# A change to a kernel

A Trainium2 kernel in Tile. Each change is traced through the code before it is run; then its result is given, and at the end why.

## The inputs

From the reference program:

~~~python
D_MODEL = 2048
BATCH = 1
SEQ = 1024
DEPTH = 1
GRID_W = 64
PLE_DIM = 256
D_ATTN = 1024
N_HEADS = 8
N_KV_HEADS = 2
HEAD_DIM = D_ATTN // N_HEADS
ROPE_THETA = 10000.0
Q_BLOCK = 128
D_SSM = 1024
SSM_GROUP = 16
N_SSM_GROUPS = D_SSM // SSM_GROUP
SSM_STATE = 64
DT_MIN = 0.001
DT_MAX = 0.1
D_MIX = D_ATTN + D_SSM
D_KV = N_KV_HEADS * HEAD_DIM
IN_SPLITS = (D_ATTN, D_KV, D_KV, D_ATTN, D_SSM, D_SSM)
D_IN = sum(IN_SPLITS)
EPS = 1e-6
kernel_name = "hybrid_gqa_axialrope_bis5_block"
~~~

The reference program's inputs, by name, type and shape:

~~~text
x: float32 [1, 1024, 2048]
p: float32 [1, 1, 1024, 256]
norm_mix: float32 [1, 2048]
w_in: float32 [1, 2048, 4608]
q_norm: float32 [1, 128]
k_norm: float32 [1, 128]
ssm_a_re: float32 [1, 2, 64, 64]
ssm_a_im: float32 [1, 2, 64, 64]
ssm_log_dt: float32 [1, 2, 64]
ssm_b_re: float32 [1, 2, 64, 64, 16]
ssm_b_im: float32 [1, 2, 64, 64, 16]
ssm_c_re: float32 [1, 2, 64, 16, 64]
ssm_c_im: float32 [1, 2, 64, 16, 64]
ssm_d: float32 [1, 1024]
w_glu: float32 [1, 1024, 2048]
b_glu: float32 [1, 2048]
w_out: float32 [1, 2048, 2048]
norm_ple: float32 [1, 2048]
w_ple_gate: float32 [1, 2048, 2048]
w_ple_proj: float32 [1, 256, 2048]
norm_final: float32 [2048]
~~~

## The kernel

This version passes the check below. Parts that the changes do not touch are left out, as marked.

~~~python
import math
from contextlib import ExitStack
import concourse.bass as bass
import concourse.tile as tile
from concourse import mybir
from concourse.masks import make_identity
from concourse._compat import with_exitstack
F32 = mybir.dt.float32
F32R = mybir.dt.float32r
I32 = mybir.dt.int32
ALU = mybir.AluOpType
AF = mybir.ActivationFunctionType
AX = mybir.AxisListType
SEQ = 1024
DM = 2048
KD = 16
HD = 128
NH = 8
NKV = 2
REP = NH // NKV
NG = 64
T = 8
C = 128
EPS = 1e-6
MAGIC = 12582912.0
LN2_HI = 0.693145751953125
LN2_LO = math.log(2.0) - LN2_HI
PI1 = 3.140625
PI2 = 0.0009670257568359375
PI3 = math.pi - PI1 - PI2
NPRM = 57
P_ER, P_EI, P_WR, P_WI, P_WN, P_RC, P_RS, P_CR, P_CI, P_RHO = 0, 8, 16, 24, 32, 40, 47, 54, 55, 56
def ssm_params(nc, pool, are, aim, ldt, sgn, prm):
    v = nc.gpsimd
    count = [0]
    def new():
        count[0] += 1
        return pool.tile([128, NG], F32, name=f"sp{count[0]}", tag="sp", bufs=40)
    def tt(a, b, op, out=None):
        out = new() if out is None else out
        v.tensor_tensor(out, a, b, op)
        return out
    def mul(a, b, out=None):
        return tt(a, b, ALU.mult, out)
    def ts(a, s1, op0, s2=None, op1=None, out=None):
        out = new() if out is None else out
        if s2 is None:
            v.tensor_scalar(out, a, s1, None, op0)
        else:
            v.tensor_scalar(out, a, s1, s2, op0, op1)
        return out
    def stt(a, s, b, op0, op1, out=None):
        return tt(ts(a, s, op0), b, op1, out)
    def rnd(a):
        return ts(ts(a, MAGIC, ALU.add), -MAGIC, ALU.add)
    def horner(x, coefs):
        acc = ts(x, coefs[-1], ALU.mult)
        for c in coefs[-2::-1]:
            acc = stt(acc, c, x, ALU.add, ALU.mult)
        return acc
    def pow2(n):
        t = ts(n, 127.0, ALU.add, 8388608.0, ALU.mult)
        i = pool.tile([128, NG], I32, name=f"spi{count[0]}", tag="spi", bufs=3)
        v.tensor_copy(i, t)
        return i.bitcast(F32)
    def exp_parts(x):
        n = rnd(ts(x, 1.0 / math.log(2.0), ALU.mult))
        r = stt(n, -LN2_HI, x, ALU.mult, ALU.add)
        r = stt(n, -LN2_LO, r, ALU.mult, ALU.add)
        p = horner(r, [1.0 / math.factorial(k) for k in range(1, 9)])
        n1 = ts(n, -126.0, ALU.max, 127.0, ALU.min)
        n2 = ts(tt(n, n1, ALU.subtract), -126.0, ALU.max, 127.0, ALU.min)
        return p, pow2(n1), pow2(n2)
    def cmul(a, b):
        re = tt(mul(a[0], b[0]), mul(a[1], b[1]), ALU.subtract)
        im = tt(mul(a[0], b[1]), mul(a[1], b[0]), ALU.add)
        return re, im
    x = ts(ldt, -250.0, ALU.max, 150.0, ALU.min)
    yield
    p, f1, f2 = exp_parts(x)
    yield
    dt = mul(stt(p, 1.0, f1, ALU.add, ALU.mult), f2)
    lre = ts(are, -1e-4, ALU.min)
    xa = ts(mul(lre, dt), -250.0, ALU.max)
    yield
    p, f1, f2 = exp_parts(xa)
    yield
    f = mul(f1, f2)
    em1 = tt(mul(f, p), ts(f, -1.0, ALU.add), ALU.add)
    rho = ts(em1, 1.0, ALU.add)
    yield
    th = mul(aim, dt)
    k = rnd(ts(th, 1.0 / math.pi, ALU.mult))
    r = stt(k, -PI1, th, ALU.mult, ALU.add)
    r = stt(k, -PI2, r, ALU.mult, ALU.add)
    r = stt(k, -PI3, r, ALU.mult, ALU.add)
    yield
    half = ts(k, 0.5, ALU.mult)
    d = tt(half, rnd(half), ALU.subtract)
    sg1 = stt(d, -8.0, d, ALU.mult, ALU.mult)
    sg = ts(sg1, 1.0, ALU.add)
    yield
    w = mul(r, r)
    q = horner(w, [(-1.0) ** j / math.factorial(2 * j + 1) for j in range(1, 7)])
    sn = mul(stt(q, 1.0, r, ALU.add, ALU.mult), sg)
    yield
    cm = horner(w, [(-1.0) ** j / math.factorial(2 * j) for j in range(1, 8)])
    cm1 = tt(mul(cm, sg), sg1, ALU.add)
    cs = ts(cm1, 1.0, ALU.add)
    yield
    l1 = tt(mul(em1, cs), cm1, ALU.add)
    li = mul(rho, sn)
    lr = mul(rho, cs)
    den = tt(mul(lre, lre), mul(aim, aim), ALU.add)
    rden = new()
    nc.vector.reciprocal(rden, den)
    yield
    def col(j):
        return prm[:, :, j]
    mul(tt(mul(l1, lre), mul(li, aim), ALU.add), rden, col(P_CR))
    mul(tt(mul(li, lre), mul(l1, aim), ALU.subtract), rden, col(P_CI))
    yield
    rho2 = mul(rho, rho)
    rho4 = mul(rho2, rho2)
    mul(rho4, rho4, col(P_RHO))
    ph = (cs, sn)
    for _ in range(3):
        ph = cmul(ph, ph)
        yield
    conj = (ph[0], ts(ph[1], -1.0, ALU.mult))
    rot = (ph[0], ts(ph[1], sgn, ALU.mult))
    for j in range(7):
        yield
        v.tensor_copy(col(P_RC + j), rot[0])
        v.tensor_copy(col(P_RS + j), rot[1])
        if j < 6:
            rot = cmul(rot, rot)
    lam = (lr, li)
    one = new()
    v.memset(one, 1.0)
    zero = new()
    v.memset(zero, 0.0)
    e = (one, zero)
    fw, bw = slice(0, 64), slice(64, 128)
    for n in range(T + 1):
        yield
        if n < T:
            for part, t in ((fw, T - 1 - n), (bw, n)):
                v.tensor_copy(prm[part, :, P_WR + t], e[0][part])
                v.tensor_copy(prm[part, :, P_WI + t], e[1][part])
                ts(e[1][part], -1.0, ALU.mult, out=prm[part, :, P_WN + t])
        if n > 0:
            g = cmul(e, conj)
            yield
            for part, t in ((fw, T - n), (bw, n - 1)):
                v.tensor_copy(prm[part, :, P_ER + t], g[0][part])
                v.tensor_copy(prm[part, :, P_EI + t], g[1][part])
        if n < T:
            e = cmul(e, lam) if n else lam
class Kernel:
    NBIG = 33
    BUFS = {
        "W": 2, "tab": 1, "E": 1, "WT": 1, "r1": 1, "r2": 1, "vr": 1, "z": 1,
        "tz": 2, "tq": 1, "ta": 1, "tb": 1, "tc": 1,
    }
    XRAW = ("tz", "tz", "tq", "ta", "tb", "tc")
    CYCLE = ("W", "W", "tab", "E", "WT", "r1", "r2", "vr", "z")
    W_DMA, W_SPLIT = 4, 2
    SSM_PERIOD = 13
    def __init__(self, ctx, tc, ins, out):
        self.tc, self.nc, self.ctx = tc, tc.nc, ctx
        self.i, self.out = ins, out
        def pool(name, **kw):
            return ctx.enter_context(tc.tile_pool(name=name, **kw))
        self.const = pool("const", bufs=1)
        self.big = pool("big", bufs=self.NBIG)
        self.wp = pool("wp", bufs=4)
        self.sm = pool("sm", bufs=1)
        self.ps = pool("ps", bufs=1, space=bass.MemoryType.PSUM)
        self.dr = pool("dr", bufs=1, space=bass.MemoryType.DRAM)
        self.ncyc = 0
        self.bgs = []
    def bg(self, gen):
        self.bgs.append(gen)
    def tick(self):
        for g in list(self.bgs):
            try:
                next(g)
            except StopIteration:
                self.bgs.remove(g)
    def drain(self):
        while self.bgs:
            self.tick()
    def b4(self, name, shape=(128, SEQ), dt=F32):
        return self.big.tile(list(shape), dt, name=name, tag="big")
    def t2k(self, tag, shape=(128, 512), dt=F32):
        pool = self.sm if tag in self.XRAW else self.sp
        return pool.tile(list(shape), dt, name=tag, tag=tag, bufs=self.BUFS[tag])
    def cyc(self, tags=CYCLE):
        self.ncyc += 1
        return self.t2k(tags[(self.ncyc - 1) % len(tags)])
    def psA(self, name):
        return self.ps.tile([128, SEQ], F32, name=name, tag="A", bufs=2)
    def psC(self, name, shape=(128, 512)):
        return self.ps.tile(list(shape), F32, name=name, tag="C", bufs=4)
    @staticmethod
    def half(h):
        return slice(512 * h, 512 * h + 512)
    def split(self, H, L, src, scale=None):
        nc = self.nc
        if scale is None:
            nc.scalar.copy(H, src)
            nc.vector.tensor_tensor(L, src, H.bitcast(F32), ALU.subtract)
        else:
            nc.scalar.activation(H, src, AF.Copy, scale=scale)
            nc.vector.scalar_tensor_tensor(L, src, scale, H.bitcast(F32), ALU.mult, ALU.subtract)
    def rsqrt(self, ss, n, width, out):
        nc = self.nc
        v, r, t = (self.t2k(tag)[:, :width] for tag in ("ta", "tb", "tc"))
        nc.vector.tensor_scalar(v, ss, 1.0 / n, EPS, ALU.mult, ALU.add)
        nc.scalar.activation(r, v, AF.Sqrt)
        nc.vector.reciprocal(r, r)
        nc.vector.tensor_tensor(t, r, r, ALU.mult)
        nc.vector.tensor_tensor(t, t, v, ALU.mult)
        nc.vector.tensor_scalar(t, t, -0.5, 1.5, ALU.mult, ALU.add)
        nc.vector.tensor_tensor(out, r, t, ALU.mult)
    def w_plan(self):
        q = []
        def tile_(w, nk):
            q.extend((w[:, 128 * j : 128 * min(j + 4, nk)], min(4, nk - j)) for j in range(0, nk, 4))
        w_in = self.i["w_in"]
        first = self.order[:2]
        for j in range(4):
            for kind, n in first:
                q.append((w_in[self.COL[kind] + n, :, self.half(j)], 4))
        for kind, n in self.order[2:]:
            tile_(w_in[self.COL[kind] + n], KD)
        for _ in range(2):
# ... lines 239 to 249 left out
    def w_dma(self):
        src, k = self.wq[len(self.w_raw)]
        raw = self.wp.tile([128, 512], F32, name="wraw", tag="wraw", bufs=3)
        self.nc.sync.dma_start(raw[:, : k * 128], src)
        self.w_raw.append(raw)
    def w_split(self):
        n = len(self.w_hl)
        k = self.wq[n][1]
        H = self.wp.tile([128, 4, 128], F32R, name="wH", tag="wH", bufs=4)
        L = self.wp.tile([128, 4, 128], F32R, name="wL", tag="wL", bufs=4)
        self.split(H[:, :k], L[:, :k], self.w_raw[n].rearrange("p (k m) -> p k m", m=128)[:, :k])
        self.w_raw[n] = None
        self.w_hl.append((H, L))
    def w_next(self):
        n = self.wi
        while len(self.w_raw) < min(n + self.W_DMA + 1, len(self.wq)):
            while len(self.w_hl) < len(self.w_raw) - 2:
                self.w_split()
            self.w_dma()
        while len(self.w_hl) < min(n + self.W_SPLIT + 1, len(self.wq)):
            self.w_split()
        self.wi += 1
        r = self.w_hl[n]
        self.w_hl[n] = None
        return r
    def consts(self):
        nc, c = self.nc, self.const
        self.vec = c.tile([128, 80], F32, name="vec")
        nc.sync.dma_start(self.vec, self.i["vec"])
        self.g_mix = self.vec[:, 0:16]
        self.g_ple = self.vec[:, 16:32]
        self.g_fin = self.vec[:, 32:48]
        self.b_glu = self.vec[:, 48:64]
        self.g_q = self.vec[:, 64:65]
        self.g_k = self.vec[:, 65:66]
        self.ident = c.tile([128, 128], F32, name="ident")
        make_identity(nc, self.ident)
        self.ones = c.tile([128, 128], F32, name="ones")
        nc.gpsimd.memset(self.ones, 1.0)
        self.mask = c.tile([128, C], F32, name="mask")
        nc.gpsimd.memset(self.mask, 1.0)
        nc.gpsimd.memset(self.mask[0:64, 0:1], 0.0)
        nc.gpsimd.memset(self.mask[64:128, C - 1 : C], 0.0)
        self.dT = c.tile([64, NG], F32, name="dT")
        self.rope_t = c.tile([128, 2, 64], F32, name="rope_t")
        self.Bm = []
        for j in range(2):
            t = c.tile([128, 2, 2, 48], F32, name=f"Bm{j}")
            nc.gpsimd.memset(t, 0.0)
            self.Bm.append(t)
        self.rq = c.tile([128, NH * T], F32, name="rq")
        self.rqs = c.tile([128, NH * T], F32, name="rqs")
        self.xsq = c.tile([128, SEQ], F32, name="xsq")
    def scratch(self):
        def d(name, shape=(128, SEQ)):
            return self.dr.tile(list(shape), F32, name=name)
        self.d_u = [d(f"d_u{n}", (T, 128, C)) for n in range(8)]
        self.d_y = [d(f"d_y{n}", (T, 128, C)) for n in range(8)]
        self.d_ga = [d(f"d_ga{n}") for n in range(8)]
        self.d_gs = [d(f"d_gs{n}") for n in range(8)]
        self.d_q = [d(f"d_q{n}") for n in range(NH)]
        self.d_k = [d(f"d_k{n}") for n in range(NKV)]
        self.d_v = [d(f"d_v{n}") for n in range(NKV)]
        self.d_o = [d(f"d_o{n}") for n in range(NH)]
        self.d_h = [[d(f"d_h{f}_{n}", (128, 512)) for n in range(KD)] for f in range(2)]
        self.d_prm = d("d_prm", (128, NG, NPRM))
    def x_dma(self, k):
        if k >= KD:
            return
        for h in range(2):
            xt = self.xp.tile([128, 512], F32, name="xraw", tag="xraw", bufs=10)
            self.nc.sync.dma_start(xt, self.i["xT"][k][:, self.half(h)])
            self.xraw.append(xt)
    def x_split(self, k):
        nc = self.nc
        H = self.b4(f"hH{k}", dt=F32R)
        L = self.b4(f"hL{k}", dt=F32R)
        self.hH.append(H)
        self.hL.append(L)
        for h in range(2):
            s = self.half(h)
            xt = self.xraw.pop(0)
            self.split(H[:, s], L[:, s], xt, self.g_mix[:, k : k + 1])
            if k == 0:
                nc.scalar.activation(self.xsq[:, s], xt, AF.Square)
            else:
                sq = self.xp.tile([128, 512], F32, name="xq", tag="xq", bufs=4)
                eng = nc.vector if h else nc.gpsimd
                if h:
                    nc.scalar.activation(sq, xt, AF.Square)
                else:
                    nc.gpsimd.tensor_tensor(sq, xt, xt, ALU.mult)
                eng.tensor_tensor(self.xsq[:, s], self.xsq[:, s], sq, ALU.add)
    def x_rstd(self):
        nc = self.nc
        pcs = [self.psC("xss") for _ in range(2)]
        for h in range(2):
            nc.tensor.matmul(pcs[h], self.ones, self.xsq[:, self.half(h)], start=True, stop=True)
        for h in range(2):
            self.rsqrt(pcs[h], DM, 512, self.xsq[:, self.half(h)])
        self.rstd = self.xsq
    def mm_k(self, ps, w, kk, k):
        nc = self.nc
        H, L = w
        rH, rL = self.hH[k], self.hL[k]
        for h in range(2):
            s = self.half(h)
            nc.tensor.matmul(ps[h], H[:, kk, :], rH[:, s], start=(k == 0), stop=False)
            nc.tensor.matmul(ps[h], H[:, kk, :], rL[:, s], start=False, stop=False)
        for h in range(2):
            nc.tensor.matmul(ps[h], L[:, kk, :], rH[:, self.half(h)], start=False, stop=(k == KD - 1))
    def psA2(self, name):
        t = self.psA(name)
        return [t[:, 0:512], t[:, 512:1024]]
    def inproj(self, kind, n, ps=None):
        ps = self.psA2(f"z{kind}{n}") if ps is None else ps
        for k in range(KD):
            if k % 4 == 0:
                w = self.w_next()
            self.mm_k(ps, w, k % 4, k)
            self.tick()
        self.bg(getattr(self, "fin_" + kind)(n, ps))
    def evac(self, ps, h):
        z = self.t2k("tz")
        self.nc.vector.tensor_tensor(z, ps[h], self.rstd[:, self.half(h)], ALU.mult)
        return z, self.half(h)
    def fin_u(self, j, ps):
        for h in range(2):
            z, s = self.evac(ps, h)
            yield
            self.nc.sync.dma_start(
                self.d_u[j][4 * h : 4 * h + 4].rearrange("t f c -> f t c"), z.rearrange("p (t c) -> p t c", t=4)
            )
    def fin_gate(self, dst, ps):
        for h in range(2):
            z, s = self.evac(ps, h)
            self.nc.scalar.activation(z, z, AF.Silu)
            yield
            yield
            self.nc.sync.dma_start(dst[:, s], z)
    def fin_ga(self, j, ps):
        return self.fin_gate(self.d_ga[j], ps)
    def fin_gs(self, j, ps):
        return self.fin_gate(self.d_gs[j], ps)
    def fin_v(self, j, ps):
        nc = self.nc
        for h in range(2):
            z, s = self.evac(ps, h)
            yield
            pc = self.psC("vtr")
            for b in range(4):
                nc.tensor.transpose(pc[:, 128 * b : 128 * b + 128], z[:, 128 * b : 128 * b + 128], self.ident)
            o = self.t2k("tq")
            nc.scalar.copy(o, pc)
            yield
            nc.sync.dma_start(self.d_v[j][:, s], o)
    def rope_ap(self, which, p, h):
        n = p.stop - p.start
        if p.start < 64:
            return self.rope_t[p, which, 0:16][:, None, :, None].to_broadcast((n, 4, 16, 8))
        a = self.rope_t[p, which, 32 * h : 32 * h + 32].rearrange("p (t j) -> p t j", t=4)
        return a[:, :, None, :].to_broadcast((n, 4, 16, 8))
    def rope(self, z, g, dst, h):
        nc = self.nc
        def v4(a):
            return a.rearrange("p (t b j) -> p t b j", t=4, j=8)
        nc.vector.tensor_scalar(z, z, g, None, ALU.mult)
        t2 = self.t2k("ta")
        for a in range(4):
            b = a ^ 1
            nc.sync.dma_start(t2[32 * b : 32 * b + 32], z[32 * a : 32 * a + 32])
        yield
        yield
        yield
        for p in (slice(0, 64), slice(64, 128)):
            nc.vector.tensor_tensor(v4(t2[p]), v4(t2[p]), self.rope_ap(1, p, h), ALU.mult)
        for p in (slice(0, 64), slice(64, 128)):
            nc.vector.tensor_tensor(v4(z[p]), v4(z[p]), self.rope_ap(0, p, h), ALU.mult)
        nc.vector.tensor_tensor(z, z, t2, ALU.add)
        yield
        yield
        nc.sync.dma_start(dst, z)
    def fin_q(self, j, ps):
        nc = self.nc
        for h in range(2):
            z, s = self.evac(ps, h)
            sq = self.t2k("tq")
            nc.scalar.activation(sq, z, AF.Square)
            yield
            yield
            pc = self.psC("qss")
            for b in range(4):
                nc.tensor.matmul(
                    pc[:, b : b + 1], sq[:, 128 * b : 128 * b + 128], self.ones[:, 0:1], start=True, stop=True
                )
            nc.vector.tensor_copy(self.rq[:, T * j + 4 * h : T * j + 4 * h + 4], pc[:, 0:4])
            yield from self.rope(z, self.g_q, self.d_q[j][:, s], h)
        if j == NH - 1:
            self.rsqrt(self.rq, HD, NH * T, self.rqs)
            nc.vector.tensor_scalar(self.rqs, self.rqs, HD ** -0.5, None, ALU.mult)
            nc.vector.tensor_scalar(self.rq, self.rqs, -1.0, None, ALU.mult)
    def fin_k(self, j, ps):
        nc = self.nc
        for h in range(2):
            z, s = self.evac(ps, h)
            sq = self.t2k("tq")
            nc.scalar.activation(sq, z, AF.Square)
            yield
            yield
            pc = self.psC("kss")
            nc.tensor.matmul(pc, self.ones, sq, start=True, stop=True)
            self.rsqrt(pc, HD, 512, sq)
            nc.vector.tensor_tensor(z, z, sq, ALU.mult)
            yield
            yield from self.rope(z, self.g_k, self.d_k[j][:, s], h)
    def params(self, pool):
        nc = self.nc
        src = {}
        for k in ("a_re", "a_im", "ldt"):
            src[k] = pool.tile([128, NG], F32, name=k)
            nc.sync.dma_start(src[k], self.i[k])
        nc.sync.dma_start(self.dT[32:48], self.i["dT"])
        nc.sync.dma_start(self.rope_t, self.i["rope"])
        sgn = pool.tile([128, 1], F32, name="sgn")
        nc.gpsimd.memset(sgn[0:64], 1.0)
        nc.gpsimd.memset(sgn[64:128], -1.0)
        prm = pool.tile([128, NG, NPRM], F32, name="prm")
        yield from ssm_params(nc, pool, src["a_re"], src["a_im"], src["ldt"], sgn, prm)
        nc.sync.dma_start(self.d_prm, prm)
    def ssm_load(self, b):
        sm, nc = self.sp, self.nc
        pb = sm.tile([128, 2, NPRM], F32, name="pb", tag="pb", bufs=2)
        nc.sync.dma_start(pb, self.d_prm[:, 2 * b : 2 * b + 2, :])
        bc = sm.tile([128, 2, 4, 16], F32, name="bc", tag="bc", bufs=2)
        nc.sync.dma_start(bc, self.i["bc"][:, 2 * b : 2 * b + 2])
        return pb, bc
    def ssm_outer(self, dst, xr, xi, pb, cols):
        gp, sm = self.nc.gpsimd, self.sp
        sh = (128, 2, T, 16)
        m1 = sm.tile([128, 2, T, 16], F32, name="m1", tag="p1", bufs=1)
        m2 = sm.tile([128, 2, T, 16], F32, name="m2", tag="p2", bufs=1)
        def wide(a):
            return a[:, :, None, :].to_broadcast(sh)
        def pw(j):
            return pb[:, :, j : j + T][:, :, :, None].to_broadcast(sh)
        for ri, (ja, jb, op) in enumerate(cols):
            gp.tensor_tensor(m1, wide(xr), pw(ja), ALU.mult)
            gp.tensor_tensor(m2, wide(xi), pw(jb), ALU.mult)
            gp.tensor_tensor(dst[:, ri].rearrange("p g (t h) -> p g t h", t=T), m1, m2, op)
    def ssm_E(self, b, pb, bc):
        sm, gp = self.sp, self.nc.gpsimd
        m1 = sm.tile([128, 2, 16], F32, name="m1", tag="p1", bufs=1)
        m2 = sm.tile([128, 2, 16], F32, name="m2", tag="p2", bufs=1)
        bb = sm.tile([128, 2, 2, 16], F32, name="bb", tag="bb", bufs=1)
        cr, ci = (pb[:, :, j : j + 1].to_broadcast((128, 2, 16)) for j in (P_CR, P_CI))
        for ri, (x, y, op) in enumerate(((cr, ci, ALU.subtract), (ci, cr, ALU.add))):
            gp.tensor_tensor(m1, bc[:, :, 0], x, ALU.mult)
            gp.tensor_tensor(m2, bc[:, :, 1], y, ALU.mult)
# ... lines 508 to 511 left out
        E = self.t2k("E", (128, 2, 2, 128))
        self.ssm_outer(E, bb[:, 0], bb[:, 1], pb, ((P_ER, P_EI, ALU.subtract), (P_EI, P_ER, ALU.add)))
        return E
    def ssm_W(self, b, pb, bc):
        sm, gp = self.sp, self.nc.gpsimd
        W = self.t2k("W", (128, 2, 2, 128))
        self.ssm_outer(W, bc[:, :, 2], bc[:, :, 3], pb, ((P_WR, P_WI, ALU.subtract), (P_WN, P_WR, ALU.subtract)))
        dd = sm.tile([64, 2, 16], F32, name="dd", tag="dd", bufs=1)
        gp.tensor_tensor(
            dd[32:48],
            self.ident[32:48, 32:48][:, None, :].to_broadcast((16, 2, 16)),
            self.dT[32:48, 2 * b : 2 * b + 2][:, :, None].to_broadcast((16, 2, 16)),
            ALU.mult,
        )
        tab = self.t2k("tab", (128, 2, 2, C))
        gp.memset(tab[:, 0, :, 0:1], 1.0)
        gp.memset(tab[:, 1, :, 0:1], 0.0)
        t1 = sm.tile([128, 2, 2, C // 2], F32, name="tb1", tag="p1", bufs=1)
        t2 = sm.tile([128, 2, 2, C // 2], F32, name="tb2", tag="p2", bufs=1)
        for j in range(7):
# ... lines 532 to 534 left out
            rs = pb[:, :, P_RS + j][:, None, :, None].to_broadcast(sh)
            a, c_, s_ = tab[:, :, :, 0:n], t1[:, :, :, 0:n], t2[:, :, :, 0:n]
            gp.tensor_tensor(c_, a, rc, ALU.mult)
            gp.tensor_tensor(s_, a, rs, ALU.mult)
            gp.tensor_tensor(tab[:, 0, :, n : 2 * n], c_[:, 0], s_[:, 1], ALU.subtract)
            gp.tensor_tensor(tab[:, 1, :, n : 2 * n], c_[:, 1], s_[:, 0], ALU.add)
        d0 = sm.tile([128, 2, C], F32, name="d0", tag="d0", bufs=1)
# ... lines 542 to 549 left out
    def ssm_WT(self, E):
        nc = self.nc
        tr = self.psC("etr", (128, 2, 2, 128))
        for ri in range(2):
            for g in range(2):
                nc.tensor.transpose(tr[:, ri, g, :], E[:, ri, g, :], self.ident)
        WT = self.t2k("WT", (128, 2, 2, 128))
        nc.scalar.copy(WT, tr)
        return WT
    def ssm_U(self, b):
        U = self.sp.tile([128, 2, C], F32, name="U", tag="U", bufs=2)
        j, g0 = b // 4, (b % 4) * 32
        for g in range(2):
            self.nc.sync.dma_start(U[:, g, :], self.d_u[j][:, g0 + 16 * g : g0 + 16 * g + 16, :])
        return U
    def ssm(self):
        nc, sm = self.nc, self.sp
        sh = (128, 2, 2 * C)
        nb = NG // 2
        ld = [self.ssm_load(0), self.ssm_load(1)]
        yield
        E = self.ssm_E(0, *ld[0])
        Wn = self.ssm_W(0, *ld[0])
        U = self.ssm_U(0)
        for _ in range(6):
            yield
        WT = self.ssm_WT(E)
        for _ in range(6):
            yield
        def f(a):
            return a.rearrange("p g c -> p (g c)")
        for b in range(nb):
# ... lines 582 to 584 left out
            V = self.psC("V", sh)
            for g in range(2):
                for ri in range(2):
                    nc.tensor.matmul(V[:, ri, C * g : C * g + C], WT[:, ri, g, :], U[:, g, :], start=True, stop=True)
            kp = self.psC("kp", (128, 2, T, 16))
            for g in range(2):
                for ri in range(2):
                    nc.tensor.matmul(kp[0:48, g], Bm[:, ri, g, :], W[:, ri, g, :], start=(ri == 0), stop=(ri == 1))
            cs = f(tab[:, 0])[:, None, :].to_broadcast(sh)
            sn = f(tab[:, 1])[:, None, :].to_broadcast(sh)
            t1, t2, vr, z = (self.t2k(tag, sh) for tag in ("r1", "r2", "vr", "z"))
            nc.vector.tensor_tensor(t1, V, cs, ALU.mult)
            nc.vector.tensor_tensor(t2, V, sn, ALU.mult)
            nc.vector.tensor_tensor(vr[:, 0], t1[:, 0], t2[:, 1], ALU.add)
            nc.vector.tensor_tensor(vr[:, 1], t1[:, 1], t2[:, 0], ALU.subtract)
            df = f(d0)
            N = 2 * C
            for r in range(2):
                nc.vector.tensor_tensor_scan(
                    z[0:64, r, 1:N], df[0:64, 0 : N - 1], vr[0:64, r, 0 : N - 1], 0.0, op0=ALU.mult, op1=ALU.add
                )
                nc.vector.tensor_tensor_scan(
                    z[64:128, r, 0 : N - 1][:, ::-1],
                    df[64:128, 1:N][:, ::-1],
                    vr[64:128, r, 1:N][:, ::-1],
                    0.0,
                    op0=ALU.mult,
# ... lines 612 to 616 left out
            k0 = sm.tile([16, 2, 16], F32, name="k0", tag="k0", bufs=1)
            nc.vector.tensor_tensor(k0, kp[32:48, :, 0, :], dd[32:48], ALU.add)
            ks = sm.tile([48, 2, T, 16], F32, name="ks", tag="ks", bufs=1)
# ... lines 620 to 622 left out
            if b + 1 < nb:
                E = self.ssm_E(b + 1, *ld[(b + 1) % 2])
            u1, u2 = self.t2k("r1", sh), self.t2k("r2", sh)
            nc.vector.tensor_tensor(u1, z, cs, ALU.mult)
            nc.vector.tensor_tensor(u2, z, sn, ALU.mult)
            S = self.t2k("vr", sh)
# ... lines 629 to 635 left out
            kd = self.dr.tile([16, 2, 240], F32, name="kd", tag="kd", bufs=3)
            nc.sync.dma_start(kd[:, :, 0:128], ks[0:16].rearrange("p g t h -> p g (t h)"))
            nc.sync.dma_start(kd[:, :, 128:240], ks[32:48, :, 1:T, :].rearrange("p g t h -> p g (t h)"))
            if b + 1 < nb:
                Un = self.ssm_U(b + 1)
# ... lines 641 to 643 left out
            M = sm.tile([128, 2, 128], F32, name="M", tag="M", bufs=1)
            for g in range(2):
                src = kd[:, g, :]
                nc.sync.dma_start(M[:, g, :], bass.AP(kd.tensor, src.offset, [[16, T], [480, 16], [1, 128]]))
            left -= 1
            yield
            if b + 1 < nb:
                WT = self.ssm_WT(E)
            left -= 1
            yield
            left -= 1
            yield
            Y = self.psC("Y", (128, 2, C))
            for g in range(2):
                nc.tensor.matmul(Y[:, g], M[:, g, :], U[:, g, :], start=True, stop=False)
                for ri in range(2):
                    nc.tensor.matmul(
                        Y[:, g], W[:, ri, g, :], S[:, ri, C * g : C * g + C], start=False, stop=(ri == 1)
                    )
            ys = sm.tile([128, 2, C], F32, name="ys", tag="ys", bufs=2)
            nc.scalar.copy(ys, Y)
            left -= 1
            yield
            j, g0 = b // 4, (b % 4) * 32
            for g in range(2):
                nc.sync.dma_start(self.d_y[j][:, g0 + 16 * g : g0 + 16 * g + 16, :], ys[:, g, :])
            if b + 2 < nb:
                ld[b % 2] = self.ssm_load(b + 2)
            if b + 1 < nb:
                U = Un
            while left > 0:
                left -= 1
                yield
    def load_split(self, name, src):
        H, L = self.b4(name + "H", dt=F32R), self.b4(name + "L", dt=F32R)
        raws = []
        for h in range(2):
            raw = self.cyc()
            self.nc.sync.dma_start(raw, src[:, self.half(h)])
            raws.append(raw)
        for h in range(2):
            yield
            self.split(H[:, self.half(h)], L[:, self.half(h)], raws[h])
        self.att[name] = (H, L)
    def load_ga(self, h):
        ga = self.b4(f"ga{h}")
        self.nc.sync.dma_start(ga, self.d_ga[h])
        self.att[f"ga{h}"] = ga
    def attn_scores(self, b):
        nc, sm = self.nc, self.sp
        h, t = b // T, b % T
        qH, qL = self.att[f"q{h}"]
        kH, kL = self.att[f"k{h // REP}"]
        S = self.psA(f"S{h}_{t}")
        qs = slice(C * t, C * t + C)
        for n in range(2):
            s = self.half(n)
            nc.tensor.matmul(S[:, s], qH[:, qs], kH[:, s], start=True, stop=False)
            nc.tensor.matmul(S[:, s], qH[:, qs], kL[:, s], start=False, stop=False)
        for n in range(2):
            s = self.half(n)
            nc.tensor.matmul(S[:, s], qL[:, qs], kH[:, s], start=False, stop=True)
        col = T * h + t
        mx = sm.tile([128, 4], F32, name="mx", tag="mx", bufs=6)
        return S, mx, col
    def attn_max(self, S, mx, col):
        nc = self.nc
        nc.vector.reduce_max(mx[:, 0:1], S, axis=AX.X)
        nc.vector.tensor_tensor(mx[:, 1:2], mx[:, 0:1], self.rq[:, col : col + 1], ALU.mult)
    def attn_exp(self, S, mx, col):
        P = self.b4(f"P{col}")
        self.nc.scalar.activation(
            P, S, AF.Exp, bias=mx[:, 1:2], scale=self.rqs[:, col : col + 1], accum_out=mx[:, 2:3]
        )
        return P, mx
    def attn_norm(self, P, mx):
        nc = self.nc
        nc.scalar.activation(P[:, 512:1024], P[:, 512:1024], AF.Copy, scale=mx[:, 3:4])
        nc.vector.tensor_scalar(P[:, 0:512], P[:, 0:512], mx[:, 3:4], None, ALU.mult)
    def attn_tr(self, P, PT, bi):
        nc = self.nc
        for hf in range(2):
            pc = self.psC("ptr", (128, 4, 128))
            for b in range(4):
                nc.tensor.transpose(pc[:, b], P[:, 512 * hf + 128 * b : 512 * hf + 128 * b + 128], self.ident)
            H, L = PT[hf]
            o = slice(128 * bi, 128 * bi + 128)
            nc.scalar.copy(H[:, :, o], pc)
            nc.vector.tensor_tensor(L[:, :, o], pc, H[:, :, o].bitcast(F32), ALU.subtract)
    def attn_pv(self, o, PT, h, hf):
        nc = self.nc
        vH, vL = self.att[f"v{h // REP}"]
        H, L = PT[hf]
        for k in range(4):
            kt = 4 * hf + k
            ks = slice(128 * kt, 128 * kt + 128)
            nc.tensor.matmul(o, vH[:, ks], H[:, k], start=(kt == 0), stop=False)
            nc.tensor.matmul(o, vH[:, ks], L[:, k], start=False, stop=False)
            nc.tensor.matmul(o, vL[:, ks], H[:, k], start=False, stop=(kt == 7))
    def attn_first(self):
        yield from self.load_split("k0", self.d_k[0])
        yield from self.load_split("q0", self.d_q[0])
        yield from self.load_split("v0", self.d_v[0])
        self.load_ga(0)
    def attn_next(self, h):
        if h % REP == 0:
            yield from self.load_split(f"k{h // REP}", self.d_k[h // REP])
            yield from self.load_split(f"v{h // REP}", self.d_v[h // REP])
        yield from self.load_split(f"q{h}", self.d_q[h])
        self.load_ga(h)
    def attention(self):
        nc = self.nc
        NB = NH * T
        P, PT = {}, {}
        for b in range(NB + 4):
# ... lines 759 to 778 left out
            if b < NB:
                P[b] = self.attn_exp(*st)
            else:
                yield b - NB
            c = b - 4
            if c >= 0:
                h, pr = c // T, (c % T) // 2
                if c % 2 == 0:
                    self.o_ps = self.psC("pv", (128, 256))
                self.attn_pv(self.o_ps, PT[c // 2], h, c % 2)
                if c % 2 == 1:
                    del PT[c // 2]
                    ga = self.att[f"ga{h}"]
                    s = slice(256 * pr, 256 * pr + 256)
                    nc.vector.tensor_tensor(ga[:, s], self.o_ps, ga[:, s], ALU.mult)
                    if pr == 3:
                        nc.sync.dma_start(self.d_o[h], ga)
            self.tick()
    def hl(self, name):
        return self.b4(name, (128, 2, 512), F32R)
    def mm_half(self, ps, nk, xs):
        nc = self.nc
        for k in range(nk):
            if k % 4 == 0:
                H, L = self.w_next()
# ... lines 804 to 806 left out
            x = xs[k]
            nc.tensor.matmul(ps, H[:, k % 4], x[:, 0], start=(k == 0), stop=False)
            nc.tensor.matmul(ps, H[:, k % 4], x[:, 1], start=False, stop=False)
            nc.tensor.matmul(ps, L[:, k % 4], x[:, 0], start=False, stop=(k == nk - 1))
            if k % 2:
                self.tick()
    def rstd_half(self, acc, out):
        pc = self.psC("hss")
        self.nc.tensor.matmul(pc, self.ones, acc, start=True, stop=True)
        self.rsqrt(pc, DM, 512, out)
    def y_load(self, hf):
        raw = []
        for j in range(8):
            t = self.cyc()
            self.nc.sync.dma_start(
                t.rearrange("p (t c) -> p t c", t=4),
                self.d_y[j][4 - 4 * hf : 8 - 4 * hf].rearrange("t f c -> f t c"),
            )
            raw.append(t)
        return raw
    def y_gelu(self, raw):
        for t in raw:
            self.nc.scalar.activation(t, t, AF.Gelu_apprx_tanh)
    def y_split(self, hf, raw, yg):
        for j in range(8):
            x = self.hl(f"yg{hf}_{j}")
            v = x.rearrange("p r (t c) -> p r t c", t=4)
            self.split(v[:, 0], v[:, 1], raw[j].rearrange("p (t c) -> p t c", t=4)[:, ::-1, :])
            yg[j] = x
            yield
    def o_load(self, hf, mix, js=range(8)):
        for j in js:
            t = self.cyc()
            self.nc.sync.dma_start(t, self.d_o[j][:, self.half(hf)])
            yield
            yield
            x = self.hl(f"ma{hf}_{j}")
            self.split(x[:, 0], x[:, 1], t)
            mix[j] = x
    def fin_glu(self, hf, n, pv, pg, gs, mix):
        nc = self.nc
        sg = self.t2k("tz")
        nc.scalar.activation(sg, pg, AF.Sigmoid, bias=self.b_glu[:, n + 8 : n + 9])
        nc.vector.scalar_tensor_tensor(sg, pv, self.b_glu[:, n : n + 1], sg, ALU.add, ALU.mult)
        nc.vector.tensor_tensor(sg, sg, gs, ALU.mult)
        yield
        x = self.hl(f"ms{hf}_{n}")
        self.split(x[:, 0], x[:, 1], sg)
        mix[8 + n] = x
    def fin_h(self, hf, n, ph, xr, hg):
# ... lines 857 to 862 left out
        if n == 0:
            nc.scalar.activation(acc, xr, AF.Square)
        else:
            s2 = self.t2k("tz")
            nc.scalar.activation(s2, xr, AF.Square)
            nc.gpsimd.tensor_tensor(acc, acc, s2, ALU.add)
        yield
        nc.sync.dma_start(self.d_h[hf][n], xr)
    def fin_g(self, hf, n, pg, pp, ho, hp):
        nc = self.nc
        acc = self.xsq[:, 512:1024]
        t = self.t2k("tz")
        nc.vector.tensor_tensor(t, pg, self.xsq[:, 0:512], ALU.mult)
        nc.scalar.activation(t, t, AF.Sigmoid)
# ... lines 877 to 885 left out
    def finish(self, hf, hs):
        nc = self.nc
        acc = self.xsq[:, 512:1024]
        self.rstd_half(acc, acc)
        for n in range(16):
            o = self.t2k("tz" if hf == 0 else "tz")
            nc.vector.scalar_tensor_tensor(o, hs[n], self.g_fin[:, n : n + 1], acc, ALU.mult, ALU.mult)
            nc.sync.dma_start(self.out[n][:, self.half(hf)], o)
            yield
    def p_load(self, hf, pT):
        for k in range(2):
            t = self.cyc()
            self.nc.sync.dma_start(t, self.i["pT"][k][:, self.half(hf)])
            yield
            x = self.hl(f"pt{hf}_{k}")
            self.split(x[:, 0], x[:, 1], t)
            pT[k] = x
# ... lines 903 to 943 left out
    COL = {"q": 0, "k": 8, "v": 10, "ga": 12, "u": 20, "gs": 28}
# ... lines 945 to 951 left out
    def run(self):
# ... lines 953 to 957 left out
        xpool = self.tc.tile_pool(name="xp", bufs=1)
# ... lines 959 to 977 left out
        prm_pool = self.tc.tile_pool(name="prm", bufs=1)
# ... lines 979 to 994 left out
        for i, (kind, j) in enumerate(self.order[3:]):
            if i == 5:
                assert params not in self.bgs
                prm_pool.__exit__(None, None, None)
                self.sp = self.ctx.enter_context(self.tc.tile_pool(name="ssm", bufs=1))
# ... lines 1000 to 1023 left out
def kernel_body(ctx: ExitStack, tc: tile.TileContext, ins: dict, out: bass.AP):
    with tc.manual_schedule():
        Kernel(ctx, tc, ins, out).run()
# ... lines 1027 to 1029 left out
    def tok(m):
        d = m.shape[-1]
        return m.reshape(C, T, d).transpose(2, 1, 0).reshape(d // 128, 128, SEQ)
    def w(m):
        k, n = m.shape
        return m.reshape(k // 128, 128, n // 128, 128).transpose(2, 1, 0, 3).reshape(n // 128, 128, k)
    def vec(v):
        return v.reshape(-1, 128).T
    def st(m):
        return m.transpose(0, 2, 1).reshape(128, NG)
# ... lines 1040 to 1076 left out
def unlayout(o):
    import numpy as np
    return np.ascontiguousarray(o.reshape(DM, T, C).transpose(2, 1, 0).reshape(1, SEQ, DM))
_INS = ["xT", "pT", "w_in", "w_glu", "w_out", "w_gate", "w_proj", "vec", "dT", "a_re", "a_im", "ldt", "bc", "rope"]
def kernel(**inputs):
# ... lines 1082 to 1088 left out
    for name in _INS:
        arr = laid[name]
        arrays[f"in_{name}_dram"] = arr
        aps[name] = nc.dram_tensor(
            f"in_{name}_dram", arr.shape, _mybir.dt.from_np(arr.dtype), kind="ExternalInput"
        ).ap()
    out = nc.dram_tensor("out_0_dram", (KD, 128, SEQ), _mybir.dt.float32, kind="ExternalOutput").ap()
# ... lines 1096 to 1100 left out
~~~

## The check

Each version is built for the chip and then run in the instruction-level simulator with its race detector on. The run must end, and the outputs must be finite and agree with the reference within bounds. A version can fail by a data race, a semaphore race, a deadlock, NaN or inf, wrong values, a read of memory that it has not written, or a refusal by the build. The simulator fills memory that was never written with NaN and refuses most reads of bytes that still belong to an earlier tile. Tile gives a tile its slot at its first write; tiles of one tag take their slots in the order in which the code first writes them, while other ready work may be reordered; a deadlock over slots is found when the kernel is built.

## Change 1, to the kernel above

~~~diff
--- before.py
+++ after.py
@@ -31,7 +31,7 @@
 NPRM = 57
 P_ER, P_EI, P_WR, P_WI, P_WN, P_RC, P_RS, P_CR, P_CI, P_RHO = 0, 8, 16, 24, 32, 40, 47, 54, 55, 56
 def ssm_params(nc, pool, are, aim, ldt, sgn, prm):
-    v = nc.gpsimd
+    v = nc.vector
     count = [0]
     def new():
         count[0] += 1
@@ -50,13 +50,17 @@
             v.tensor_scalar(out, a, s1, s2, op0, op1)
         return out
     def stt(a, s, b, op0, op1, out=None):
-        return tt(ts(a, s, op0), b, op1, out)
+        out = new() if out is None else out
+        v.scalar_tensor_tensor(out, a, s, b, op0, op1)
+        return out
     def rnd(a):
         return ts(ts(a, MAGIC, ALU.add), -MAGIC, ALU.add)
     def horner(x, coefs):
         acc = ts(x, coefs[-1], ALU.mult)
-        for c in coefs[-2::-1]:
+        for n, c in enumerate(coefs[-2::-1]):
             acc = stt(acc, c, x, ALU.add, ALU.mult)
+            if n % 3 == 2:
+                yield
         return acc
     def pow2(n):
         t = ts(n, 127.0, ALU.add, 8388608.0, ALU.mult)
@@ -67,7 +71,7 @@
         n = rnd(ts(x, 1.0 / math.log(2.0), ALU.mult))
         r = stt(n, -LN2_HI, x, ALU.mult, ALU.add)
         r = stt(n, -LN2_LO, r, ALU.mult, ALU.add)
-        p = horner(r, [1.0 / math.factorial(k) for k in range(1, 9)])
+        p = yield from horner(r, [1.0 / math.factorial(k) for k in range(1, 9)])
         n1 = ts(n, -126.0, ALU.max, 127.0, ALU.min)
         n2 = ts(tt(n, n1, ALU.subtract), -126.0, ALU.max, 127.0, ALU.min)
         return p, pow2(n1), pow2(n2)
@@ -77,13 +81,13 @@
         return re, im
     x = ts(ldt, -250.0, ALU.max, 150.0, ALU.min)
     yield
-    p, f1, f2 = exp_parts(x)
+    p, f1, f2 = yield from exp_parts(x)
     yield
     dt = mul(stt(p, 1.0, f1, ALU.add, ALU.mult), f2)
     lre = ts(are, -1e-4, ALU.min)
     xa = ts(mul(lre, dt), -250.0, ALU.max)
     yield
-    p, f1, f2 = exp_parts(xa)
+    p, f1, f2 = yield from exp_parts(xa)
     yield
     f = mul(f1, f2)
     em1 = tt(mul(f, p), ts(f, -1.0, ALU.add), ALU.add)
@@ -101,10 +105,10 @@
     sg = ts(sg1, 1.0, ALU.add)
     yield
     w = mul(r, r)
-    q = horner(w, [(-1.0) ** j / math.factorial(2 * j + 1) for j in range(1, 7)])
+    q = yield from horner(w, [(-1.0) ** j / math.factorial(2 * j + 1) for j in range(1, 7)])
     sn = mul(stt(q, 1.0, r, ALU.add, ALU.mult), sg)
     yield
-    cm = horner(w, [(-1.0) ** j / math.factorial(2 * j) for j in range(1, 8)])
+    cm = yield from horner(w, [(-1.0) ** j / math.factorial(2 * j) for j in range(1, 8)])
     cm1 = tt(mul(cm, sg), sg1, ALU.add)
     cs = ts(cm1, 1.0, ALU.add)
     yield
@@ -123,6 +127,7 @@
     rho2 = mul(rho, rho)
     rho4 = mul(rho2, rho2)
     mul(rho4, rho4, col(P_RHO))
+    v = nc.gpsimd
     ph = (cs, sn)
     for _ in range(3):
         ph = cmul(ph, ph)
@@ -161,9 +166,9 @@
     NBIG = 33
     BUFS = {
         "W": 2, "tab": 1, "E": 1, "WT": 1, "r1": 1, "r2": 1, "vr": 1, "z": 1,
-        "tz": 2, "tq": 1, "ta": 1, "tb": 1, "tc": 1,
+        "tz": 2, "tq": 2, "zz": 1, "t4": 1,
     }
-    XRAW = ("tz", "tz", "tq", "ta", "tb", "tc")
+    XRAW = ("tz", "tq", "zz", "t4")
     CYCLE = ("W", "W", "tab", "E", "WT", "r1", "r2", "vr", "z")
     W_DMA, W_SPLIT = 4, 2
     SSM_PERIOD = 13
@@ -216,7 +221,9 @@
             nc.vector.scalar_tensor_tensor(L, src, scale, H.bitcast(F32), ALU.mult, ALU.subtract)
     def rsqrt(self, ss, n, width, out):
         nc = self.nc
-        v, r, t = (self.t2k(tag)[:, :width] for tag in ("ta", "tb", "tc"))
+        vr = self.t2k("t4", (128, 2, 512))
+        v, r = vr[:, 0, :width], vr[:, 1, :width]
+        t = self.t2k("zz", (128, 2, 512))[:, 0, :width]
         nc.vector.tensor_scalar(v, ss, 1.0 / n, EPS, ALU.mult, ALU.add)
         nc.scalar.activation(r, v, AF.Sqrt)
         nc.vector.reciprocal(r, r)
@@ -299,6 +306,7 @@
             self.Bm.append(t)
         self.rq = c.tile([128, NH * T], F32, name="rq")
         self.rqs = c.tile([128, NH * T], F32, name="rqs")
+        self.rk = c.tile([128, T], F32, name="rk")
         self.xsq = c.tile([128, SEQ], F32, name="xsq")
     def scratch(self):
         def d(name, shape=(128, SEQ)):
@@ -409,59 +417,73 @@
             return self.rope_t[p, which, 0:16][:, None, :, None].to_broadcast((n, 4, 16, 8))
         a = self.rope_t[p, which, 32 * h : 32 * h + 32].rearrange("p (t j) -> p t j", t=4)
         return a[:, :, None, :].to_broadcast((n, 4, 16, 8))
-    def rope(self, z, g, dst, h):
+    def rope(self, z, g, dst):
         nc = self.nc
         def v4(a):
             return a.rearrange("p (t b j) -> p t b j", t=4, j=8)
         nc.vector.tensor_scalar(z, z, g, None, ALU.mult)
-        t2 = self.t2k("ta")
+        yield
+        yield
+        t2 = self.t2k("t4", (128, SEQ))
         for a in range(4):
             b = a ^ 1
             nc.sync.dma_start(t2[32 * b : 32 * b + 32], z[32 * a : 32 * a + 32])
-        yield
-        yield
-        yield
-        for p in (slice(0, 64), slice(64, 128)):
-            nc.vector.tensor_tensor(v4(t2[p]), v4(t2[p]), self.rope_ap(1, p, h), ALU.mult)
-        for p in (slice(0, 64), slice(64, 128)):
-            nc.vector.tensor_tensor(v4(z[p]), v4(z[p]), self.rope_ap(0, p, h), ALU.mult)
-        nc.vector.tensor_tensor(z, z, t2, ALU.add)
+        for _ in range(4):
+            yield
+        for h in range(2):
+            s = self.half(h)
+            for p in (slice(0, 64), slice(64, 128)):
+                nc.vector.tensor_tensor(v4(t2[p, s]), v4(t2[p, s]), self.rope_ap(1, p, h), ALU.mult)
+                nc.vector.tensor_tensor(v4(z[p, s]), v4(z[p, s]), self.rope_ap(0, p, h), ALU.mult)
+                yield
+            nc.vector.tensor_tensor(z[:, s], z[:, s], t2[:, s], ALU.add)
         yield
         yield
         nc.sync.dma_start(dst, z)
+    def sumsq(self, ps):
+        nc = self.nc
+        z = self.t2k("zz", (128, SEQ))
+        sqs = []
+        for h in range(2):
+            s = self.half(h)
+            nc.vector.tensor_tensor(z[:, s], ps[h], self.rstd[:, s], ALU.mult)
+            sq = self.t2k("tq")
+            nc.scalar.activation(sq, z[:, s], AF.Square)
+            sqs.append(sq)
+        yield
+        yield
+        yield
+        pc = self.psC("qss")
+        for t in range(T):
+            sq = sqs[t // 4][:, 128 * (t % 4) : 128 * (t % 4) + 128]
+            nc.tensor.matmul(pc[:, t : t + 1], sq, self.ones[:, 0:1], start=True, stop=True)
+        return z, pc
     def fin_q(self, j, ps):
         nc = self.nc
-        for h in range(2):
-            z, s = self.evac(ps, h)
-            sq = self.t2k("tq")
-            nc.scalar.activation(sq, z, AF.Square)
-            yield
-            yield
-            pc = self.psC("qss")
-            for b in range(4):
-                nc.tensor.matmul(
-                    pc[:, b : b + 1], sq[:, 128 * b : 128 * b + 128], self.ones[:, 0:1], start=True, stop=True
-                )
-            nc.vector.tensor_copy(self.rq[:, T * j + 4 * h : T * j + 4 * h + 4], pc[:, 0:4])
-            yield from self.rope(z, self.g_q, self.d_q[j][:, s], h)
+        z, pc = yield from self.sumsq(ps)
+        nc.vector.tensor_copy(self.rq[:, T * j : T * j + T], pc[:, 0:T])
+        yield from self.rope(z, self.g_q, self.d_q[j])
         if j == NH - 1:
             self.rsqrt(self.rq, HD, NH * T, self.rqs)
             nc.vector.tensor_scalar(self.rqs, self.rqs, HD ** -0.5, None, ALU.mult)
             nc.vector.tensor_scalar(self.rq, self.rqs, -1.0, None, ALU.mult)
     def fin_k(self, j, ps):
         nc = self.nc
-        for h in range(2):
-            z, s = self.evac(ps, h)
-            sq = self.t2k("tq")
-            nc.scalar.activation(sq, z, AF.Square)
-            yield
-            yield
-            pc = self.psC("kss")
-            nc.tensor.matmul(pc, self.ones, sq, start=True, stop=True)
-            self.rsqrt(pc, HD, 512, sq)
-            nc.vector.tensor_tensor(z, z, sq, ALU.mult)
-            yield
-            yield from self.rope(z, self.g_k, self.d_k[j][:, s], h)
+        z, pc = yield from self.sumsq(ps)
+        nc.vector.tensor_copy(self.rk, pc[:, 0:T])
+        self.rsqrt(self.rk, HD, T, self.rk)
+        for h in range(2):
+            dg = self.t2k("tq", (128, 4, 128))
+            for b in range(4):
+                t = 4 * h + b
+                nc.vector.tensor_scalar(dg[:, b], self.ident, self.rk[:, t : t + 1], None, ALU.mult)
+            yield
+            yield
+            pc = self.psC("kbc")
+            nc.tensor.matmul(pc, self.ones, dg.rearrange("p b c -> p (b c)"), start=True, stop=True)
+            nc.vector.tensor_tensor(z[:, self.half(h)], pc, z[:, self.half(h)], ALU.mult)
+            yield
+        yield from self.rope(z, self.g_k, self.d_k[j])
     def params(self, pool):
         nc = self.nc
         src = {}
@@ -660,7 +682,7 @@
                     nc.tensor.matmul(
                         Y[:, g], W[:, ri, g, :], S[:, ri, C * g : C * g + C], start=False, stop=(ri == 1)
                     )
-            ys = sm.tile([128, 2, C], F32, name="ys", tag="ys", bufs=2)
+            ys = sm.tile([128, 2, C], F32, name="ys", tag="ys", bufs=1)
             nc.scalar.copy(ys, Y)
             left -= 1
             yield
~~~

### Trace

Step 1. The hunks in order.
- `v = nc.vector` in `ssm_params`: the scalar chain moves from GpSimd to VectorE.
- `stt`: one `scalar_tensor_tensor` replaces two instructions; one tag "sp" tile less per call.
- `horner` and `exp_parts` become generators; four call sites take `yield from`.
- `v = nc.gpsimd` after P_RHO: later operations return to GpSimd.
- `BUFS`/`XRAW`: "ta", "tb", "tc" go; "tq" has 2 slots; "zz" and "t4" have one each, in pool `sm`.
- `rsqrt`: v and r are halves of a "t4" tile, t is part of a "zz" tile.
- New constant `rk`, [128, 8].
- `rope` works on both halves at once, with t2 in "t4" as [128, 1024].
- New `sumsq`: z in "zz", squares in "tq", eight single-column matmuls into one tag C bank.
- `fin_q` and `fin_k` use `sumsq`; `fin_k` spreads rstd through diagonal matrices in "tq".
- `ys` goes from 2 slots to 1.

Step 2. Does the late `v = nc.gpsimd` reach the helpers? `tt`, `ts` and `stt` read `v` from the enclosing scope when called, so they follow the reassignment. After it the code calls only `cmul`, `ts`, copies and memsets; no `stt` is called there. This closes.

Step 3. Is the fused `stt` the same arithmetic? The old form was `ts(a, s, op0)` then op1 with b; the new one is (a op0 s) op1 b in the same order, fp32 inside. All operands are SBUF tiles from partition 0, so no quadrant mismatch arises. `rnd` remains two stored instructions. In `pow2` the largest value is 254 × 8388608 = 2130706432, below 2^31. This closes.

Step 4. Can the 40 "sp" slots run short? Each `stt` now allocates one tile, not two, so the distance from any tile to its last reader shrinks or stays. Tag "spi" takes two tiles per `exp_parts`; the fourth takes the first one's slot, and that one was last read in `dt`, written earlier. This closes.

Step 5. Does `assert params not in self.bgs` still hold? The old generator has 11 yields through P_CI, 3 for squaring, 7 for rotations, and 9 + 8 in the power loop: 38. `horner` yields at n = 2 and 5. Eight coefficients give 7 trips and 2 yields, twice; six give 5 trips and 1; seven give 6 trips and 2. That is 7 more, 45. The five passes i = 0 to 4 of the printed loop, if each is one `inproj`, give 80 ticks. The loop's remaining lines and where `params` is queued are left out, but the count has ample room.

Step 6. Space, in bytes per partition. `big` is 33 × 4096 = 135168; `wp` is 11 × 2048 = 22528; `const` is 8800 with `rk`; `sm` is 2×2048 + 2×2048 + 4096 + 4096 = 16384. The sum is 182880. With `xp` (14 × 2048 = 28672) it is 211552. With the printed ssm tiles (nine 2048-byte slots, pb 960 padded, bc 1024, p1 and p2 2048, bb 256, dd 128, d0 1024, U 2048, k0 128, ks 1024, M 1024, ys 1024, mx 192) the pool is 29312 and the sum 212192. The Trainium skill's SBUF page gives about 208 KiB usable, 212992. Both fit narrowly on the printed tiles; a second `ys` slot would not. Left-out lines of `ssm`, `ssm_E` and `ssm_W` could hold more, so this is a small residual doubt.

Step 7. The "t4" and "zz" slots in `x_rstd`. First `rsqrt(pcs[0], ...)`: v and r share one "t4" tile and t holds "zz"; the last reader is `tensor_tensor(out, r, t, ...)`. The second call's first writes follow that reader in the code. Each tile's release precedes the next one's need. This closes.

Step 8. `fin_q` by hand. The `next` calls: sumsq yields 3 times, rope 2 + 4 + 4 + 2 = 12, so 15 yields, and the 16th `next` writes `dma_start(dst, z)` and ends. One `inproj` gives 16 ticks, so the generator ends in the last tick, before the next one's "zz" write. For j = 7, `rsqrt` comes after that DMA: its new "zz" tile waits on the DMA's completion, which needs nothing later. Its "t4" tile follows t2's last reader likewise. The two squares fit the two "tq" slots. The single-column matmuls each clear written-bits in the bank, but none accumulates afterwards, and data is kept. This closes.

Step 9. `fin_k` by hand. `z, pc = yield from self.sumsq(ps)` returns a z from `z = self.t2k("zz", (128, SEQ))`, already written in both halves. The next lines are `tensor_copy(self.rk, ...)` and `self.rsqrt(self.rk, HD, T, self.rk)`. Inside, `t = self.t2k("zz", (128, 2, 512))[:, 0, :width]` asks for another "zz" tile, first written by `nc.vector.tensor_tensor(t, r, r, ALU.mult)`. `BUFS` says `"zz": 1`. Is z finished by then? No: later come `nc.vector.tensor_tensor(z[:, self.half(h)], pc, z[:, self.half(h)], ALU.mult)`, all of `rope`, and `dma_start(dst, z)`.

Step 10. Following that cycle. A tile's release depends on all its accessors. The write of t needs z's slot; z's release needs the final DMA, which needs the rope products, which need `z *= pc`. That `pc` comes from a matmul on `dg`, and `dg` is ident times `self.rk`, which `rsqrt` writes through `tensor_tensor(out, r, t, ...)`, a reader of t. So t waits for z's release and z's release waits for t by data alone. Reordering cannot break it, and another interleaving of generators cannot either, since both requests sit in one generator. Does the narrow width help? Only eight columns are used, but the slot is granted whole.

Step 11. Remaining places. `fin_k` has 3 + 6 + 12 = 21 yields and runs 6 `next` calls into the following projection; a `fin_q` or `fin_k` following directly would ask for "zz" too early, but the order is left out. "t4" in `fin_k` is free of overlap: rsqrt's tile is last read before rope's t2 is written. The diagonal product is sound: ones times diag(rk) gives rk of each column on every partition. One `ys` slot is safe: its two DMAs are written before the next block's copy. Any use of `XRAW` for loads at the end lies in left-out lines.

Step 12. Weighing. The certain fault is step 9's: two live "zz" tiles with one slot, tied by data, on every schedule and for the first k head. The space margin and the unseen order are only possible faults. The forecast is that the build finds a slot deadlock when it places the "zz" tile of `rsqrt` within `fin_k`.

Verdict before the run: it deadlocks (chance of passing: 4 in 100).

### Result

The version deadlocked.

~~~text
DeadlockException: Deadlock detected!
Tile zz_2477 (needed by I-2481, InstTensorTensor from kernel.py::230) is waiting for a slot of tag 'zz' (without tag= or offset=, a tile's tag is its name) of pool 'sm' (bufs=1); all of that tag's slots are held by zz_2431.
Tile wraw_2543 (needed by I-2544, InstDMACopy from kernel.py::260) is waiting for a slot of tag 'wraw' (without tag= or offset=, a tile's tag is its name) of pool 'wp' (bufs=3); all of that tag's slots are held by wraw_2279, wraw_2413, wraw_2490.
Tile dd_2637 (needed by I-2638, InstTensorTensor from kernel.py::542) is waiting for a slot of tag 'dd' (without tag= or offset=, a tile's tag is its name) of pool 'ssm' (bufs=1); all of that tag's slots are held by dd_2363.
If the tiles on a line above must be live at the same time, raise bufs= for their tag or give some of them another tag.
  line 1118, in kernel: with _tile.TileContext(nc) as tc:
~~~

## Trying a fix

Steps 9 and 10: zz_2431 is z, zz_2477 the `t` of `rsqrt` (I-2481); the wraw and dd waits follow. `t` can live in `out`, needing no slot. Step 11's overrun, likely harmful, is the same slip: without the loop's six yields `fin_k` ends in 16 ticks.

~~~diff
--- before.py
+++ after.py
@@ -224,5 +224,5 @@
         vr = self.t2k("t4", (128, 2, 512))
         v, r = vr[:, 0, :width], vr[:, 1, :width]
-        t = self.t2k("zz", (128, 2, 512))[:, 0, :width]
+        t = out
         nc.vector.tensor_scalar(v, ss, 1.0 / n, EPS, ALU.mult, ALU.add)
         nc.scalar.activation(r, v, AF.Sqrt)
@@ -478,10 +478,7 @@
                 t = 4 * h + b
                 nc.vector.tensor_scalar(dg[:, b], self.ident, self.rk[:, t : t + 1], None, ALU.mult)
-            yield
-            yield
             pc = self.psC("kbc")
             nc.tensor.matmul(pc, self.ones, dg.rearrange("p b c -> p (b c)"), start=True, stop=True)
             nc.vector.tensor_tensor(z[:, self.half(h)], pc, z[:, self.half(h)], ALU.mult)
-            yield
         yield from self.rope(z, self.g_k, self.d_k[j])
     def params(self, pool):
~~~

`rsqrt` now asks only for "t4". At the printed calls `out` differs from v and r, and ss, even when it is `rk`, is read before `out` is overwritten. `fin_k` has 3 + 12 = 15 yields, as `fin_q` has, so its DMA is written before the next z asks for "zz". No space is added. The narrow SBUF total and left-out uses of `XRAW` remain the main risks. Chance of passing: 76 in 100.

The patched version passed the check.

The patch cures the fault: `t` lives in `out`, so `rsqrt` asks for no "zz" slot. The removal of six yields rests on a guess at the left-out order; no run tested it alone, and it gives up spacing in `fin_k`. "is the same slip" is loose: an overrun would lie between two generators. "the wraw and dd waits follow" is likely but not shown. The patched version was not run on a chip.

## Why change 1 failed

A slot is granted only when its holder has been released, and a tile is released only after its last accessor. The first half comes from the message and the count from `BUFS`. So a helper's scratch tile may not share a single slot with a tile whose remaining uses need the helper's result. Before the change `rsqrt` worked in "ta", "tb" and "tc" while z sat in "tz", so no such wait arose.

On a chip. The build stops while the instructions are being ordered, so no program exists and nothing reaches a chip.

The trace in hindsight. The forecast was right, by the right cause; steps 9 and 10 decided it and hold. Step 1 miscounts the call sites in `ssm_params` that take `yield from`: the diff has five, three of `horner` (one of them inside `exp_parts`) and two of `exp_parts`, not four; the forecast does not rest on it. Step 5 rested partly on left-out lines, as did the space margin of step 6 and the order of projections in step 11. The patched version passes, so the space margin suffices for the check. It does not settle the doubt about the order, since its `fin_k` has 15 yields and no longer runs on as step 11 feared.

To carry over. When scratch tiles of a helper are moved to a shared tag, check at every call whether the caller still holds a tile of that tag whose later use needs the helper's result, and count the tag's slots against that.
